# A change to a kernel

A Trainium2 kernel in Tile. Each change is traced through the code before it is run; then its result is given, and at the end why.

## The inputs

From the reference program:

~~~python
D_MODEL = 1024
BATCH = 1
SEQ = 2048
DEPTH = 1
DN_HEADS = 8
DN_HEAD_DIM = 128
DN_WIDTH = DN_HEADS * DN_HEAD_DIM
DN_CONV = 3
DN_CHUNK = 64
HY_WIDTH = 1024
HY_CONV = 3
HY_POS_DIM = 33
HY_FILTER_HIDDEN = 64
HY_MIN_DECAY = 3.07
HY_MAX_DECAY = 15.35
NORM_EPS = 1e-6
IN_SIZES = (3 * DN_WIDTH, DN_WIDTH, 2 * DN_HEADS, 2 * DN_HEADS,
            3 * HY_WIDTH, HY_WIDTH, 2 * D_MODEL)
IN_WIDTH = 4 * DN_WIDTH + 4 * DN_HEADS + 4 * HY_WIDTH + 2 * D_MODEL
kernel_name = "hybrid_gdn_hyena_parallel_encoder"
_drawn_inputs = setup_inputs
def setup_inputs(seed: int = 0) -> dict:
    key = jax.random.key(seed)
    ks = jax.random.split(key, 24)
    f32 = jnp.float32
    nrm = lambda k, shape, scale: jax.random.normal(k, shape, f32) * scale
    Dp = DEPTH
    x = jax.random.normal(ks[0], (BATCH, SEQ, D_MODEL), f32)
    norm_in_w = 1.0 + nrm(ks[1], (Dp, D_MODEL), 0.02)
    w_in = nrm(ks[2], (Dp, D_MODEL, IN_WIDTH), D_MODEL ** -0.5)
    dn_conv_w = nrm(ks[3], (Dp, DN_CONV, 3 * DN_WIDTH), DN_CONV ** -0.5)
    dn_a_log = jnp.log(jax.random.uniform(ks[4], (Dp, 2, DN_HEADS), f32, 1.0, 16.0))
    dt = jnp.exp(jax.random.uniform(ks[5], (Dp, 2, DN_HEADS), f32, math.log(1e-3), math.log(1e-1)))
    dn_dt_bias = dt + jnp.log(-jnp.expm1(-dt))
    dn_norm_w = 1.0 + nrm(ks[6], (Dp, DN_HEAD_DIM), 0.02)
    hy_conv_w = nrm(ks[7], (Dp, HY_CONV, 3 * HY_WIDTH), HY_CONV ** -0.5)
    hy_w1 = nrm(ks[8], (Dp, HY_POS_DIM, HY_FILTER_HIDDEN), HY_POS_DIM ** -0.5)
    hy_b1 = nrm(ks[9], (Dp, HY_FILTER_HIDDEN), 0.02)
    hy_w2 = nrm(ks[10], (Dp, HY_FILTER_HIDDEN, HY_FILTER_HIDDEN), HY_FILTER_HIDDEN ** -0.5)
    hy_b2 = nrm(ks[11], (Dp, HY_FILTER_HIDDEN), 0.02)
    hy_w3 = nrm(ks[12], (Dp, HY_FILTER_HIDDEN, 2 * HY_WIDTH), 0.1 * HY_FILTER_HIDDEN ** -0.5)
    hy_freq = 1.0 + nrm(ks[13], (Dp, HY_FILTER_HIDDEN), 0.02)
    base_decay = jnp.log(jnp.linspace(HY_MIN_DECAY, HY_MAX_DECAY, HY_WIDTH, dtype=f32))
    hy_log_decay = jnp.tile(base_decay, 2)[None, :] + nrm(ks[14], (Dp, 2 * HY_WIDTH), 0.05)
    hy_bias = nrm(ks[15], (Dp, HY_WIDTH), 0.1)
    w_dn_out = nrm(ks[16], (Dp, DN_WIDTH, D_MODEL), DN_WIDTH ** -0.5)
    w_hy_out = nrm(ks[17], (Dp, HY_WIDTH, D_MODEL), HY_WIDTH ** -0.5)
    w_out = nrm(ks[18], (Dp, D_MODEL, D_MODEL), D_MODEL ** -0.5)
    norm_out_w = 1.0 + nrm(ks[19], (D_MODEL,), 0.02)
    return {"x": x, "norm_in_w": norm_in_w, "w_in": w_in, "dn_conv_w": dn_conv_w,
            "dn_a_log": dn_a_log, "dn_dt_bias": dn_dt_bias, "dn_norm_w": dn_norm_w,
            "hy_conv_w": hy_conv_w, "hy_w1": hy_w1, "hy_b1": hy_b1, "hy_w2": hy_w2,
            "hy_b2": hy_b2, "hy_w3": hy_w3, "hy_freq": hy_freq, "hy_log_decay": hy_log_decay,
            "hy_bias": hy_bias, "w_dn_out": w_dn_out, "w_hy_out": w_hy_out, "w_out": w_out,
            "norm_out_w": norm_out_w}
def setup_inputs(seed=0):
    import zlib
    import numpy as np
    out = dict(_drawn_inputs(seed))
    spreads = {}
    factors = {'norm_in_w': 3.9,
     'dn_norm_w': 64.0,
     'hy_b1': 7.012,
     'hy_b2': 6.454,
     'hy_freq': 8.0,
     'norm_out_w': 8.045,
     'dn_a_log': 3.807,
     'dn_dt_bias': 2.7}
    for name, (base, spread) in spreads.items():
        noise = np.random.default_rng([zlib.crc32(name.encode()), seed]).standard_normal(out[name].shape)
        drawn = base * np.exp(spread * noise) if base else spread * noise
        out[name] = __import__('jax').numpy.asarray(drawn.astype(out[name].dtype))
    for name, factor in factors.items():
        out[name] = (out[name] * factor).astype(out[name].dtype)
    return out
~~~

## The kernel

This version passes the check below. Parts that the changes do not touch are left out, as marked.

~~~python
import math
from contextlib import ExitStack
from functools import partial
import numpy as np
import concourse.bacc as _bacc
import concourse.bass as bass
import concourse.tile as _tile
from concourse import mybir
from concourse.bass_utils import run_bass_kernel_spmd as _run
F32 = mybir.dt.float32
F32R = mybir.dt.float32r
AF = mybir.ActivationFunctionType
ALU = mybir.AluOpType
AX = mybir.AxisListType
PSUM = bass.MemoryType.PSUM
DRAM = bass.MemoryType.DRAM
L = 2048
D = 1024
H = 8
# ... lines 20 to 27 stand in the diff
    h = ((u + 0x7FF + ((u >> 12) & 1)) & np.uint32(0xFFFFF000)).view(np.float32)
    return [h, v - h]
def _fft_consts():
# ... lines 31 to 44 left out
    mi = np.zeros((32, 2, 64, 64, 2))
# ... lines 46 to 102 left out
    w3 = g(hy_w3)[0]
# ... lines 104 to 125 left out
def many(g, n):
    for i, _ in enumerate(g):
        if i % n == n - 1:
            yield
def pace(g, n, m):
    k = 0
    for i, _ in enumerate(g):
# ... lines 133 to 135 left out
class Ring:
    def __init__(self, pool, n, shape, dt, name):
        self.t = [pool.tile(shape, dt, name=f"{name}{i}") for i in range(n)]
        self.i = 0
    def next(self):
        t = self.t[self.i % len(self.t)]
        self.i += 1
        return t
class K:
    def __init__(self, nc, tc, A, out):
        self.nc, self.tc, self.A, self.out = nc, tc, A, out
        self.filler = iter(())
        self.later = []
    def load(self, out, in_):
        self.nc.sync.dma_start(out=out, in_=in_)
    def store(self, out, in_):
        self.nc.sync.dma_start(out=out, in_=in_)
    def split(self, h, l, src, eng_h=None, eng_l=None):
        nc = self.nc
        if eng_h == "act":
            nc.scalar.activation(h, src, AF.Copy)
        else:
            (eng_h or nc.vector).tensor_copy(h, src)
        (eng_l or nc.gpsimd).tensor_tensor(l, src, h.bitcast(F32), op=ALU.subtract)
    def mm3(self, ps, ah, al, bh, bl, first=True, last=True):
        nc = self.nc
        nc.tensor.matmul(ps, lhsT=ah, rhs=bh, start=first, stop=False)
        nc.tensor.matmul(ps, lhsT=ah, rhs=bl, start=False, stop=False)
        nc.tensor.matmul(ps, lhsT=al, rhs=bh, start=False, stop=last)
    def consts(self, pool, dram):
        nc, A = self.nc, self.A
        t = pool.tile([128, 6, 128], F32, name="masks")
        self.load(t, A["masks"])
        self.ms = [t[:, 0], t[:, 2]]
# ... lines 170 to 175 stand in the diff
        nc = self.nc
        P, N = y.shape
        k = pool.tile([P, N], F32, name="rk", tag=f"rk{P}")
# ... lines 179 to 188 left out
    def filt_hidden(self, pp, hd_dram):
        nc, tc, A = self.nc, self.tc, self.A
        N = 256
        with tc.tile_pool(name="fh", bufs=1, side="right") as cp:
# ... lines 193 to 206 left out
            for ck in range(L * 2 // N + 1):
# ... lines 208 to 216 left out
                if prev is not None:
                    p2 = pp.tile([128, N], F32, name="p2", tag="fb")
                    nc.tensor.matmul(p2, lhsT=w2, rhs=prev, start=True, stop=True)
                    y2 = cp.tile([128, N], F32, name="y2")
# ... lines 221 to 224 left out
                    for d in range(2):
                        ps_, cs = slice(64 * d, 64 * d + 64), slice(32 * d, 32 * d + 32)
# ... lines 227 to 232 left out
    def filt_taps(self, pp, hd_dram, rk_dram):
        nc, tc, A = self.nc, self.tc, self.A
        N = 256
        with tc.tile_pool(name="ft", bufs=1, side="right") as cp:
# ... lines 237 to 242 left out
            self.split(fkh, fkl, fk)
            prev = None
            for i in range(4 * 32 + 1):
                if i < 4 * 32:
# ... lines 247 to 253 stand in the diff
                        self.split(w3h, w3l, w3)
                        ld = cp.tile([128, N], F32, name="ld")
                        for r in range(4):
                            self.load(ld[32 * r:32 * r + 32], A["ld"][r % 2:r % 2 + 1, cs].broadcast_to([32, N]))
                        nc.scalar.activation(ld, ld, AF.Exp)
                    hd = cp.tile([128, 128], F32, name="hd", bufs=2)
                    self.load(hd, hd_dram[:, 128 * p:128 * p + 128])
                    hh = cp.tile([128, 128], F32R, name="hh", bufs=2)
                    hl = cp.tile([128, 128], F32R, name="hl", bufs=2)
# ... lines 263 to 274 stand in the diff
                    fl = cp.tile([128, N], F32R, name="fl", bufs=2)
                    self.split(fh, fl, f)
                if prev is not None:
# ... lines 278 to 284 stand in the diff
                    prev = (p, cs, fh, fl)
                yield
    def filt_freq(self, pp, rk_dram, kf_dram):
# ... lines 288 to 301 stand in the diff
                    h = cp.tile([128, N], F32R, name="h")
                    l = cp.tile([128, N], F32R, name="l")
# ... lines 304 to 310 stand in the diff
                    self.store(kf_dram[qs, :, qcs], ev)
                if i < 4 * 32:
                    prev = (s, cs, m, h, l)
                yield
    def conv_freq(self, pp, ru_dram, kf_dram, r2_dram):
        nc, tc, A = self.nc, self.tc, self.A
        sl = lambda t: t.rearrange("a (b s) c -> (a b) s c", s=32)
        ru, r2 = sl(ru_dram), sl(r2_dram)
        lo, hi = slice(0, 64), slice(64, 128)
        with tc.tile_pool(name="cf", bufs=2) as cp:
            prev = None
            for i in range(65):
                if i < 64:
                    s, c = i // 2, i % 2
                    cs = slice(512 * c, 512 * c + 512)
                    T = lambda n, dt=F32, b=1: cp.tile([128, 512], dt, name=n, bufs=b)
# ... lines 327 to 329 left out
                    raw = T("raw", b=2)
# ... lines 331 to 336 left out
                    else:
                        nc.gpsimd.memset(kk[:, 1], 0.0)
                        self.load(kk[lo, 0], kf_dram[s, lo, cs])
                        self.load(kk[64:65, 0], kf_dram[s, 64:65, cs])
                        self.load(kk[65:128, 0], kf_dram[s, 1:64, cs])
                        self.load(kk[1:64, 1], kf_dram[s, 65:128, cs])
                        self.load(kk[65:128, 1], kf_dram[s, 65:128, cs])
                    h, l = T("h", F32R, 3), T("l", F32R, 3)
# ... lines 345 to 351 stand in the diff
                    nc.gpsimd.tensor_tensor(y2, y2, kk[:, 1], op=ALU.mult)
                    nc.gpsimd.tensor_tensor(y, y, y2, op=ALU.add)
                    yh, yl = T("h", F32R, 3), T("l", F32R, 3)
                    self.split(yh, yl, y, eng_h="act", eng_l=nc.vector)
                if prev is not None:
# ... lines 357 to 363 stand in the diff
                    prev = (s, cs, m, yh, yl)
                yield
    def conv_back(self, pp, r2_dram, xz_dram, yg_dram):
        nc, tc, A = self.nc, self.tc, self.A
        with tc.tile_pool(name="cb", bufs=1) as cp:
            fi = cp.tile([128, 64], F32, name="fi")
            self.load(fi, A["fi"])
            for cb in range(8):
                xz = cp.tile([128, L], F32, name="xz")
                self.load(xz, xz_dram[cb])
# ... lines 374 to 380 stand in the diff
                        nc.tensor.matmul(ps[:, j], lhsT=r[:, j], rhs=fi, start=True, stop=True)
                    nc.vector.tensor_tensor(v(y), ps.rearrange("p a (u n) -> p (a u) n", n=32), v(xz), op=ALU.mult)
                    if g == 3:
                        self.store(yg_dram[cb], y)
                    yield
    def prep_h(self, xp, pp, nw, q):
        nc, A = self.nc, self.A
        ts_ = slice(256 * q, 256 * q + 256)
        S = [128, 4, 256]
# ... lines 390 to 399 left out
        ps = pp.tile([128, 256], F32, name="ss")
# ... lines 401 to 403 left out
        nc.scalar.activation(rb, ps, AF.Sqrt, scale=1.0 / D, bias=self.eps)
        nc.vector.reciprocal(rb, rb)
        for i in range(2):
            ks = slice(4 * i, 4 * i + 4)
# ... lines 408 to 411 left out
    def start(self, sz_dram):
        tc, A = self.tc, self.A
        with tc.tile_pool(name="x", bufs=1, side="right") as xp, tc.tile_pool(name="xw", bufs=4, side="right") as wp, \
                tc.tile_pool(name="xpp", bufs=2, space=PSUM) as pp, tc.tile_pool(name="xpj", bufs=3, space=PSUM) as pj:
# ... lines 416 to 418 left out
            for q in range(4):
# ... lines 420 to 423 left out
                if q < 2:
                    w.append(self.load_w(wp, A["wb"][24 + 2 * q + 1]))
                if q:
                    for h in range(4):
                        self.z_out(xp, h, q - 1, self.proj(pj, w[h], q - 1), sz_dram)
            for h in range(4):
# ... lines 430 to 447 stand in the diff
        ts_ = slice(512 * q, 512 * q + 512)
        for k in range(8):
            self.mm3(ps, w[0][:, k], w[1][:, k], self.hh[:, k, ts_], self.hl[:, k, ts_], k == 0, k == 7)
            if k in (2, 5, 7):
                next(self.filler, None)
# ... lines 453 to 459 left out
        nc.scalar.activation(out, ps, AF.Copy, scale=cw[:, 1:2])
# ... lines 461 to 472 left out
    def quarters(self, wp, pp, pool, src, cw, tag, done, w=None):
# ... lines 474 to 485 left out
    def hyena_in(self, wp, pp, tp, ru_dram, xz_dram):
        nc, tc, A = self.nc, self.tc, self.A
        cw = self.chy
        with tc.tile_pool(name="hy", bufs=1) as hp:
# ... lines 490 to 518 left out
                    pt = tp.tile([128, 4, 128], F32, name="pt")
# ... lines 520 to 524 left out
                    pt = tp.tile([128, 4, 128], F32, name="pt")
                    for j in range(4):
                        nc.tensor.matmul(pt[:, j], lhsT=fau[:, j % 2], rhs=ut[g // 2][:, 2 * (g % 2) + j // 2], start=True, stop=True)
                    ev = hp.tile([128, 4, 128], F32, name="ev", bufs=2)
# ... lines 529 to 557 left out
    def gates_in(self, pp, tp):
        nc, tc, A = self.nc, self.tc, self.A
        with tc.tile_pool(name="ba", bufs=2, side="right") as dp:
            raw = dp.tile([128, 8, 32], F32, name="baw", bufs=1)
# ... lines 562 to 567 left out
            for q in range(4):
                ps = pp.tile([64, 512], F32, name="pjb", tag="pj")
                for k in range(8):
                    for i, h in enumerate((self.hh, self.hl)):
# ... lines 572 to 574 left out
                bt = dp.tile([64, 512], F32, name="bt")
                nc.scalar.activation(bt, ps, AF.Copy)
# ... lines 577 to 588 stand in the diff
        with tc.tile_pool(name="di", bufs=2) as dp:
            def sums(h, j, sq, q):
                ps = tp.tile([128, 4], F32, name="pss", tag="pt")
                for c in range(4):
                    nc.tensor.matmul(ps[:, c:c + 1], lhsT=sq[:, 128 * c:128 * c + 128], rhs=self.ones[:, 0:1], start=True, stop=True)
# ... lines 594 to 596 left out
            def turn(h, r, q):
# ... lines 598 to 600 left out
                v = dp.tile([128, 4, 128], F32, name="sq")
                nc.vector.tensor_tensor(v, ps, self.kn[:, h, 4 * q:4 * q + 4].rearrange("p (a b) -> p a b", b=1).broadcast_to([128, 4, 128]), op=ALU.mult)
                put(h, 1, q, v)
                if q == 3:
                    ready(h)
# ... lines 606 to 615 stand in the diff
                put(h, (2, 0)[j], q, r.rearrange("p (c t) -> p c t", c=4))
                sq = dp.tile([128, 512], F32, name="sq")
                nc.gpsimd.tensor_tensor(sq, r, r, op=ALU.mult)
                self.later.append(partial(sums, h, j, sq, q))
            for h in range(H):
# ... lines 621 to 628 left out
    def gates_out(self, wp, pp, gt_dram):
        nc, tc, A = self.nc, self.tc, self.A
        with tc.tile_pool(name="go", bufs=2) as dp:
            for b in range(16):
                w = self.load_w(wp, A["wb"][64 + b])
                for q in range(4):
                    ps = self.proj(pp, w, q)
                    th = dp.tile([128, 512], F32, name="th")
                    nc.scalar.activation(th, ps, AF.Tanh, scale=0.5)
                    self.store(gt_dram[b, :, 512 * q:512 * q + 512], th)
    def gates_small(self, dp, pba):
        nc, A = self.nc, self.A
        V = nc.vector
        S = [128, NCH, 16]
# ... lines 643 to 647 left out
        nc.scalar.activation(e, e, AF.Exp, scale=-1.0)
# ... lines 649 to 652 left out
        V.tensor_tensor(self.beta, m, r, op=ALU.mult)
# ... lines 654 to 661 left out
        nc.scalar.activation(e, e, AF.Exp, scale=-1.0)
# ... lines 663 to 676 left out
        nc, A = self.nc, self.A
# ... lines 678 to 686 left out
    def delta_scalars(self, pool):
        S = [128, NCH, 16]
        self.mhalf = pool.tile([128, NCH], F32, name="mhalf")
# ... lines 690 to 696 stand in the diff
    def key_scalars(self, pool, h, j):
        nc = self.nc
        s = self.ss[:, j, h]
        nc.vector.tensor_scalar(s, s, EPS, None, op0=ALU.add)
# ... lines 701 to 703 left out
        rk = pool.tile([128, NCH], F32, name="rk")
        nc.vector.reciprocal(rk, s)
# ... lines 706 to 712 stand in the diff
        for g in range(4):
            cs = slice(4 * g, 4 * g + 4)
            col = lambda t, d: t[:, cs, 8 * d + h:8 * d + h + 1].broadcast_to(S4)
            kq, pk = [], []
            for n, i in (("ka", 0), ("qa", 2)):
                t = P.tile(S4, F32, name=n)
                self.load(t, kvq[h][cs, :, i].rearrange("c p t -> p c t"))
                kq.append(t)
            yield
            for r, n in enumerate("ab"):
                t = pp.tile(S4, F32, name="pk" + n, tag="f" + n)
                for j in range(4):
# ... lines 725 to 731 stand in the diff
                nc.tensor.matmul(pd, lhsT=self.ms[d], rhs=gm, start=True, stop=True)
                e = gm
                nc.scalar.activation(e, pd, AF.Exp)
                o = P.tile(S4, F32, name="co")
                nc.gpsimd.tensor_tensor(o, e, col(self.an, d), op=ALU.mult)
# ... lines 737 to 758 stand in the diff
            n = 31 - j
            t = P.tile([128, 240], F32, name="tm")
            tv = t[:, :n * j].rearrange("p (a b) -> p a b", b=j)
            nc.vector.tensor_tensor(tv, x[:, j + 1:, j:j + 1].broadcast_to([128, n, j]),
                                    x[:, j:j + 1, :j].broadcast_to([128, n, j]), op=ALU.mult)
            nc.vector.tensor_tensor(x[:, j + 1:, :j], x[:, j + 1:, :j], tv, op=ALU.add)
            if j % 3 == 0:
                yield
        nc.gpsimd.affine_select(x, x, pattern=[[1, 32], [-1, 32]], compare_op=ALU.is_gt, fill=0.0,
                                base=0, channel_multiplier=0)
# ... lines 769 to 847 stand in the diff
            for d in range(2):
                h, c = at(n, d)
                a = P.tile([128, 3, 128], F32, name=f"kvq{d}", bufs=3)
                self.load(a, kvq[h][c])
                b = P.tile([128, 2, 128], F32, name=f"ep{d}", bufs=3)
# ... lines 853 to 862 left out
        def finish(h, g, o, msq):
            cs = slice(4 * g, 4 * g + 4)
# ... lines 865 to 871 left out
            ps = pp.tile([128, 4, 128], F32, name="tr", tag="tr")
# ... lines 873 to 952 left out
        for _ in fin:
            pass
    def evac(self, o, i):
        self.ne = getattr(self, "ne", 0) + 1
        if self.ne % 2:
            self.nc.scalar.activation(o, i, AF.Copy)
        else:
# ... lines 960 to 970 stand in the diff
        N = ts_.stop - ts_.start
        r = []
        for cb in range(8):
            f = rp.tile([128, N], F32, name="rf", bufs=2)
            self.load(f, src[cb, :, ts_])
# ... lines 976 to 980 left out
    def dn_out(self, w, pp, og_dram, gt_dram, mh_dram):
        nc, tc = self.nc, self.tc
        with tc.tile_pool(name="ro", bufs=2) as rp:
            yield
            for q in range(4):
                ts_ = slice(512 * q, 512 * q + 512)
                r = self.rows(rp, og_dram, ts_, 10)
                for b in range(8):
                    gt = rp.tile([128, 512], F32, name="gt")
# ... lines 990 to 997 stand in the diff
            for _ in self.filler:
                pass
    def hy_out(self, wy, wo, pp, yg_dram, gt_dram, mh_dram):
        nc, tc, A = self.nc, self.tc, self.A
        N = 256
        with tc.tile_pool(name="rh", bufs=2) as rp:
            nw = rp.tile([128, D], F32, name="now", bufs=1)
            self.load(nw, A["nout"].broadcast_to([128, D]))
            def last(t, mh, ml):
                ts_ = slice(128 * t, 128 * t + 128)
                os_ = slice(128 * (t % 2), 128 * (t % 2) + 128)
                x = rp.tile([128, D], F32, name="x")
                self.load(x, A["x"][ts_])
                sq = rp.tile([128, 2], F32, name="sq")
                for c in range(2):
# ... lines 1013 to 1020 stand in the diff
                r = rp.tile([128, 1], F32, name="r")
                nc.vector.tensor_tensor(r, sq[:, 0:1], sq[:, 1:2], op=ALU.add)
                nc.scalar.activation(r, r, AF.Sqrt, scale=1.0 / D, bias=self.eps)
# ... lines 1024 to 1027 left out
            for e in range(L // N + 1):
                if e < L // N:
                    ts_ = slice(N * e, N * e + N)
                    r = self.rows(rp, yg_dram, ts_, 10)
                    mh = rp.tile([128, 8, N], F32R, name="mh")
                    ml = rp.tile([128, 8, N], F32R, name="ml")
                    for b in range(8):
                        gt = rp.tile([128, N], F32, name="gt")
# ... lines 1036 to 1044 stand in the diff
                if prev:
                    for t in range(2):
                        last(2 * (e - 1) + t, *prev)
                prev = (mh, ml)
    def run(self):
        nc, tc, A = self.nc, self.tc, self.A
        with tc.tile_pool(name="dr", bufs=1, space=DRAM) as dr, tc.tile_pool(name="c", bufs=1) as cp:
            T = lambda n, *s: dr.tile(list(s), F32, name=n)
            ru, rk, r2 = T("ru", 32, 128, D), T("rk", 32, 128, D), T("r2", 32, 128, D)
# ... lines 1054 to 1063 stand in the diff
            with ExitStack() as right:
                with tc.tile_pool(name="hT", bufs=1) as hp:
                    self.hh = hp.tile([128, 8, L], F32R, name="hh")
                    self.hl = hp.tile([128, 8, L], F32R, name="hl")
# ... lines 1068 to 1074 stand in the diff
                                    yield from self.filt_freq(fp, rk, kf)
                                self.filler = pace(filter1(), 3, 4)
                                self.hyena_in(wp, pp, tp, ru, xz)
                                for _ in self.filler:
                                    pass
                            self.delta_scalars(right.enter_context(tc.tile_pool(name="sc", bufs=1, side="right", **rt)))
# ... lines 1081 to 1087 stand in the diff
                        P = right.enter_context(tc.tile_pool(name="ch", bufs=1, side="right", **rt))
                        cps = right.enter_context(tc.tile_pool(name="chp", bufs=1, space=PSUM, **rt))
                        self.filler = many(self.chain(P, cps, kvq, ep, sz, og), 2)
                        self.gates_out(wp, pp, gt)
                        for _ in self.filler:
# ... lines 1093 to 1099 stand in the diff
                        yield from self.conv_back(fp, r2, xz, yg)
                    g = self.dn_out(w, pp, og, gt[0:8], mh)
                    next(g)
                    self.filler = conv()
# ... lines 1104 to 1110 stand in the diff
def kernel(**inputs):
    arrays = {**_arrange(**inputs), **_consts()}
    nc = _bacc.Bacc("TRN2", target_bir_lowering=False, num_devices=1)
    A = {n: nc.dram_tensor(f"in_{n}", list(a.shape), mybir.dt.from_np(a.dtype), kind="ExternalInput").ap()
# ... lines 1115 to 1120 left out
~~~

## The check

Each version is built for the chip and then run in the instruction-level simulator with its race detector on. The run must end, and the outputs must be finite and agree with the reference within bounds. A version can fail by a data race, a semaphore race, a deadlock, NaN or inf, wrong values, a read of memory that it has not written, or a refusal by the build. The simulator fills memory that was never written with NaN and refuses most reads of bytes that still belong to an earlier tile. Tile gives a tile its slot at its first write; tiles of one tag take their slots in the order in which the code first writes them, while other ready work may be reordered; a deadlock over slots is found when the kernel is built.

## Change 1, to the kernel above

~~~diff
--- before.py
+++ after.py
@@ -20,8 +20,8 @@
 NCH = 16
 EPS = 1e-6
 TWO_PI = 2.0 * math.pi
-CBLK = [[(slice(0, 64), slice(32, 128)), (slice(64, 96), slice(96, 128))],
-        [(slice(64, 128), slice(0, 96)), (slice(32, 64), slice(0, 32))]]
+PAIRS = [((0, 1), (2, 3)), ((1, 0), (3, 2))]
+HALF = (slice(0, 64), slice(64, 128))
 def _split(v):
     v = np.asarray(v, np.float32)
     u = v.view(np.uint32)
@@ -170,6 +170,8 @@
         self.mi = [t[:, 1], t[:, 3]]
         self.ones = t[:, 4]
         self.ident = t[:, 5]
+        self.fold = pool.tile([128, 64], F32, name="fold")
+        nc.vector.tensor_tensor(self.fold, self.ident[:, :64], self.ident[:, 64:], op=ALU.add)
         self.eps = pool.tile([128, 1], F32, name="eps")
         nc.vector.memset(self.eps, EPS)
     def sin(self, pool, y):
@@ -247,7 +249,7 @@
                     c, p = i // 32, i % 32
                     cs = slice(N * c, N * c + N)
                     if p == 0:
-                        w3 = cp.tile([128, N], F32, name="w3", tag="f")
+                        w3 = cp.tile([128, N], F32, name="w3", tag="f", bufs=2)
                         self.load(w3, A["w3"][:, cs])
                         w3h = cp.tile([128, N], F32R, name="w3h")
                         w3l = cp.tile([128, N], F32R, name="w3l")
@@ -263,12 +265,12 @@
                     self.split(hh, hl, hd)
                     pf = pp.tile([128, N], F32, name="pf", tag="fa")
                     self.mm3(pf, hh, hl, w3h, w3l)
-                    wn = cp.tile([128, N], F32, name="wn")
+                    wn = cp.tile([128, N], F32, name="wn", bufs=2)
                     nc.scalar.activation(wn, ld, AF.Exp, scale=tn[:, p:p + 1])
-                    f = cp.tile([128, N], F32, name="f")
+                    f = cp.tile([128, N], F32, name="f", bufs=2)
                     nc.vector.tensor_tensor(f, pf, wn, op=ALU.mult)
                     if p == 0:
-                        hb = cp.tile([1, N], F32, name="hb", tag="wn")
+                        hb = cp.tile([1, N], F32, name="hb", tag="wn", bufs=2)
                         self.load(hb, A["hb"][:, cs])
                         nc.vector.tensor_tensor(f[0:1], f[0:1], hb, op=ALU.add)
                     fh = cp.tile([128, N], F32R, name="fh", bufs=2)
@@ -278,7 +280,7 @@
                     qp, qcs, qh, ql = prev
                     pk = pp.tile([128, N], F32, name="pk", tag="fb")
                     self.mm3(pk, fkh, fkl, qh, ql)
-                    ev = cp.tile([128, N], F32, name="ev")
+                    ev = cp.tile([128, N], F32, name="ev", bufs=2)
                     nc.scalar.activation(ev, pk, AF.Copy)
                     self.store(rk_dram[qp, :, qcs], ev)
                 if i < 4 * 32:
@@ -288,14 +290,14 @@
         nc, tc, A = self.nc, self.tc, self.A
         rk = rk_dram.rearrange("a (b s) c -> (a b) s c", s=32)
         N = 256
-        with tc.tile_pool(name="kf", bufs=2, side="right") as cp:
+        with tc.tile_pool(name="kf", bufs=4, side="right") as cp:
             prev = None
             for i in range(4 * 32 + 1):
                 if i < 4 * 32:
                     s, c = i // 4, i % 4
                     cs = slice(N * c, N * c + N)
                     if c == 0:
-                        m = cp.tile([128, 2, 128], F32R, name="m")
+                        m = cp.tile([128, 2, 128], F32R, name="m", bufs=2)
                         nc.gpsimd.dma_start(out=m, in_=A["mbi"][s, :, 0:2])
                     raw = cp.tile([128, N], F32, name="raw")
                     self.load(raw, rk[:, s, cs])
@@ -304,7 +306,7 @@
                     self.split(h, l, raw)
                 if prev is not None:
                     qs, qcs, qm, qh, ql = prev
-                    pk = pp.tile([128, N], F32, name="pk", tag="fb")
+                    pk = pp.tile([128, N], F32, name="pk", tag="fa" if i % 2 else "fb")
                     self.mm3(pk, qm[:, 0], qm[:, 1], qh, ql)
                     ev = cp.tile([128, N], F32, name="ev")
                     nc.scalar.activation(ev, pk, AF.Copy)
@@ -345,7 +347,7 @@
                     self.split(h, l, raw, eng_l=nc.vector)
                     px = pp.tile([128, 512], F32, name="px", tag="fa")
                     self.mm3(px, m[:, 0], m[:, 1], h, l)
-                    y, y2 = T("y"), T("y2")
+                    y, y2 = T("y", b=2), T("y2", b=2)
                     nc.scalar.activation(y2[lo], px[hi], AF.Copy, scale=-1.0)
                     nc.scalar.activation(y2[hi], px[lo], AF.Copy)
                     nc.vector.tensor_tensor(y, px, kk[:, 0], op=ALU.mult)
@@ -357,7 +359,7 @@
                     qs, qcs, qm, qh, ql = prev
                     pi = pp.tile([128, 512], F32, name="pi", tag="fb")
                     self.mm3(pi, qm[:, 2], qm[:, 3], qh, ql)
-                    ev = cp.tile([128, 512], F32, name="ev", bufs=1)
+                    ev = cp.tile([128, 512], F32, name="ev")
                     nc.scalar.activation(ev, pi, AF.Copy)
                     self.store(r2[:, qs, qcs], ev)
                 if i < 64:
@@ -374,7 +376,7 @@
                 y = cp.tile([128, L], F32, name="y")
                 v = lambda t: t.rearrange("p (n b) -> p b n", b=64)[:, 16 * g:16 * g + 16]
                 for g in range(4):
-                    r = cp.tile([128, 8, 128], F32, name="r", bufs=2)
+                    r = cp.tile([128, 8, 128], F32, name="r", bufs=4)
                     self.load(r, r2_dram[8 * g:8 * g + 8, :, 128 * cb:128 * cb + 128].rearrange("a p c -> p a c"))
                     ps = pp.tile([128, 8, 64], F32, name="py", tag="fa")
                     for j in range(8):
@@ -430,18 +432,19 @@
                 self.z_out(xp, h, 3, self.proj(pj, w[h], 3), sz_dram)
     def z_out(self, pool, h, q, ps, sz_dram):
         nc = self.nc
-        th = pool.tile([128, 512], F32, name="th", bufs=1)
-        nc.scalar.activation(th, ps, AF.Tanh, scale=0.5)
-        r = pool.tile([128, 512], F32, name="r", bufs=2)
-        nc.vector.scalar_tensor_tensor(r, th, 1.0, ps, op0=ALU.add, op1=ALU.mult)
+        r = pool.tile([128, 512], F32, name="th", bufs=2)
+        nc.scalar.activation(r, ps, AF.Tanh, scale=0.5)
+        nc.vector.scalar_tensor_tensor(r, r, 1.0, ps, op0=ALU.add, op1=ALU.mult)
         nc.vector.tensor_scalar(r, r, self.dnw, None, op0=ALU.mult)
         self.store(sz_dram[h, :, 512 * q:512 * q + 512], r)
     def load_w(self, wp, src):
-        raw = wp.tile([128, 8, 128], F32, name="wraw", bufs=1)
-        self.load(raw, src)
         wh = wp.tile([128, 8, 128], F32R, name="wh")
         wl = wp.tile([128, 8, 128], F32R, name="wl")
-        self.split(wh, wl, raw)
+        for i in range(2):
+            ks = slice(4 * i, 4 * i + 4)
+            raw = wp.tile([128, 4, 128], F32, name="wraw", bufs=1)
+            self.load(raw, src[:, ks])
+            self.split(wh[:, ks], wl[:, ks], raw)
         return wh, wl
     def proj(self, pp, w, q):
         ps = pp.tile([128, 512], F32, name="pj")
@@ -577,12 +580,6 @@
                 for j in range(4):
                     nc.tensor.matmul(pba[:, 4 * q + j], lhsT=bt[:, 128 * j:128 * j + 128], rhs=i2, start=True, stop=True)
             self.gates_small(dp, pba)
-            for d in range(2):
-                ds_ = slice(8 * d, 8 * d + 8)
-                for m, o in ((self.mi[d], self.eg), (self.ms[d], self.es), (self.ones, self.gt)):
-                    ps = tp.tile([128, NCH, 8], F32, name="cs", tag="pt")
-                    nc.tensor.matmul(ps, lhsT=m, rhs=self.g[:, :, ds_], start=True, stop=True)
-                    nc.scalar.activation(o[:, :, ds_], ps, AF.Exp)
     def delta_in(self, wp, pp, tp, kvq, sz_dram, ready):
         nc, tc, A = self.nc, self.tc, self.A
         cw = self.cdn
@@ -606,10 +603,9 @@
             def put(h, w, q, t):
                 self.store(kvq[h][4 * q:4 * q + 4, :, w].rearrange("c p t -> p c t"), t)
             def done(h, j, q, o):
-                th = dp.tile([128, 512], F32, name="th", bufs=1)
-                nc.scalar.activation(th, o, AF.Tanh)
-                r = dp.tile([128, 512], F32, name="r")
-                nc.vector.scalar_tensor_tensor(r, th, 1.0, o, op0=ALU.add, op1=ALU.mult)
+                r = dp.tile([128, 512], F32, name="th")
+                nc.scalar.activation(r, o, AF.Tanh)
+                nc.vector.scalar_tensor_tensor(r, r, 1.0, o, op0=ALU.add, op1=ALU.mult)
                 if j == 2:
                     self.later.append(partial(turn, h, r, q))
                     return
@@ -690,7 +686,7 @@
         self.nc.vector.memset(self.mhalf, -0.5)
         self.phalf = pool.tile([128, NCH], F32, name="phalf")
         self.nc.vector.memset(self.phalf, 0.5)
-        for n in ("beta", "g", "eg", "gt", "an", "es"):
+        for n in ("beta", "g", "an"):
             setattr(self, n, pool.tile(S, F32, name=n))
         self.ss = pool.tile([128, 2, H, NCH], F32, name="ss")
         self.kn = pool.tile([128, H, NCH], F32, name="kn")
@@ -706,7 +702,7 @@
         for d in range(2):
             an = self.an[:, :, 8 * d + h]
             nc.vector.scalar_tensor_tensor(an, self.beta[:, :, 8 * d + h], -1.0, rk, op0=ALU.mult, op1=ALU.mult)
-    def corr(self, P, pp, h, kvq, dg, cdr, ep):
+    def corr(self, P, pp, h, kvq, dg, c32, c64, ep):
         nc = self.nc
         S4 = [128, 4, 128]
         blk = lambda b: slice(32 * b, 32 * b + 32)
@@ -725,7 +721,7 @@
                     nc.tensor.matmul(t[:, j], lhsT=kq[0][:, j], rhs=kq[r][:, j], start=True, stop=True)
                 pk.append(t)
             for d in range(2):
-                gm = P.tile(S4, F32, name="gm")
+                gm = P.tile(S4, F32, name="gm", bufs=2)
                 nc.gpsimd.tensor_tensor(gm, self.mi[d].rearrange("p (a b) -> p a b", a=1).broadcast_to(S4), col(self.g, d), op=ALU.mult)
                 yield
                 pd = pp.tile(S4, F32, name="pd", tag="fc")
@@ -737,22 +733,25 @@
                 nc.vector.tensor_tensor(o, pk[0], o, op=ALU.mult)
                 od = P.tile([128, 4, 32], F32, name="od")
                 for b in range(4):
-                    nc.gpsimd.tensor_copy(od[blk(b)], o[blk(b), :, blk(b)])
+                    nc.scalar.activation(od[blk(b)], o[blk(b), :, blk(b)], AF.Copy)
                 self.store(dg[d, cs].rearrange("c b j i -> (b j) c i"), od)
-                for rs, ks in CBLK[d]:
-                    self.store(cdr[d, rs, cs, ks], o[rs, :, ks])
+                for u, v in PAIRS[d]:
+                    self.store(c32[blk(u), cs, blk(v)], o[blk(u), :, blk(v)])
+                self.store(c64[HALF[d], cs, HALF[1 - d]], o[HALF[d], :, HALF[1 - d]])
                 sg = 1 - 2 * d
                 nc.gpsimd.affine_select(e, e, pattern=[[0, 4], [sg, 128]], compare_op=ALU.is_ge, fill=0.0,
                                         base=0, channel_multiplier=-sg)
                 nc.vector.tensor_tensor(e, pk[1], e, op=ALU.mult)
                 self.store(ep[d, cs, :, 1].rearrange("c p i -> p c i"), e)
                 yield
-    def invert32(self, P, dg, iv):
+    def invert32(self, P, dg, nf, tf):
         nc = self.nc
         lt = P.tile([128, 32, 32], F32, name="lt")
         x = P.tile([128, 32, 32], F32, name="xi")
-        for d, t in ((0, lt), (1, x)):
-            self.load(t[64 * d:64 * d + 64], dg[d].rearrange("c b j i -> (c b) j i"))
+        lanes = lambda t, p: t.rearrange("c (a p) r s -> p (c a) (r s)", p=2)[p]
+        for v in range(4):
+            d, p = v // 2, v % 2
+            self.load((lt, x)[d][32 * v:32 * v + 32].rearrange("p a b -> p (a b)"), lanes(dg[d], p))
         nc.vector.tensor_copy(x[0:64], lt[0:64].rearrange("p a b -> p b a"))
         yield
         for j in range(1, 31):
@@ -769,79 +768,106 @@
         nc.gpsimd.memset(x.rearrange("p a b -> p (a b)")[:, 0:1024:33], 1.0)
         xt = P.tile([128, 32, 32], F32, name="xt", tag="lt")
         nc.vector.tensor_copy(xt, x.rearrange("p a b -> p b a"))
-        for w, t in ((0, x), (1, xt)):
-            self.store(iv[w].rearrange("d c b r s -> (d c b) (r s)"), t.rearrange("p a b -> p (a b)"))
+        for v in range(4):
+            d, p = v // 2, v % 2
+            f = lambda t: t[32 * v:32 * v + 32].rearrange("p a b -> p (a b)")
+            self.store(lanes(nf[p ^ d], p), f((xt, x)[d]))
+            if p == d:
+                self.store(lanes(tf, p), f((x, xt)[d]))
         yield
-    def invert(self, P, pp, E, D64, iv, cdr, ep):
+    def invert(self, P, pp, Z, nf, tf, c32, c64, ep):
         nc = self.nc
         blk = lambda b: slice(32 * b, 32 * b + 32)
-        lo, hi = slice(0, 64), slice(64, 128)
-        for n in range(8):
-            d, g = n % 2, n // 2
+        pairs = PAIRS[0] + PAIRS[1]
+        lo, hi = HALF
+        G, ptw, p2w, T = Z
+        for g in range(4):
             cs = slice(4 * g, 4 * g + 4)
-            Ed, Dd = E[d], D64.next()
-            s64, t64 = (lo, hi) if d == 0 else (hi, lo)
-            prs = ((0, 1), (2, 3)) if d == 0 else ((1, 0), (3, 2))
-            Cd = P.tile([128, 4, 128], F32, name="C", bufs=2)
-            for rs, ks in CBLK[d]:
-                self.load(Cd[rs, :, ks], cdr[d, rs, cs, ks])
-            Ec, Dc = [P.tile([128, 4, 32], F32, name=n_) for n_ in ("Ec", "Dc")]
-            for t, w in ((Ec, 1 - d), (Dc, d)):
-                self.load(t, iv[w, d, cs].rearrange("c b r s -> (b r) c s"))
-            yield
-            for b in range(4):
-                nc.gpsimd.tensor_copy(Ed[blk(b), :, blk(b)], Ec[blk(b)])
-            for b in ((0, 1), (2, 3))[d]:
-                nc.gpsimd.tensor_copy(Dd[blk(b), :, 32 * (b % 2):32 * (b % 2) + 32], Dc[blk(b)])
-            pt = P.tile([128, 4, 32], F32, name="pt")
-            for s, t in prs:
-                ps = pp.tile([128, 4, 32], F32, name="l32", tag="lv")
-                for c in range(4):
-                    nc.tensor.matmul(ps[blk(t), c], lhsT=Cd[blk(s), c, blk(t)], rhs=Dc[blk(s), c], start=True, stop=True)
-                self.evac(pt[blk(t)], ps[blk(t)])
-            yield
-            for i, (s, t) in enumerate(prs):
-                ps = pp.tile([128, 4, 32], F32, name="l32", tag="lv")
-                for c in range(4):
-                    nc.tensor.matmul(ps[blk(s), c], lhsT=pt[blk(t), c], rhs=Ec[blk(t), c], start=True, stop=True)
-                self.evac(Ed[blk(s), :, blk(t)], ps[blk(s)])
-                if i == d:
-                    ps = pp.tile([128, 4, 32], F32, name="l32", tag="lv")
-                    for c in range(4):
-                        nc.tensor.matmul(ps[blk(t), c], lhsT=Ec[blk(t), c], rhs=pt[blk(t), c], start=True, stop=True)
-                    self.evac(Dd[blk(t), :, 32 * d:32 * d + 32], ps[blk(t)])
-            yield
-            p2 = P.tile([128, 4, 64], F32, name="p2")
+            Ca, Cb = [P.tile([128, 4, 128], F32, name=n) for n in ("Ca", "Cb")]
+            Dm, Em, Sm = [P.tile([128, 4, 32], F32, name=n) for n in ("Dm", "Em", "Sm")]
+            self.load(Ca, c32[:, cs])
+            self.load(Cb, c64[:, cs])
+            for t, f in ((Dm, tf), (Em, nf[1]), (Sm, nf[0])):
+                self.load(t, f[cs].rearrange("c b r s -> (b r) c s"))
+            yield
+            ps = pp.tile([128, 4, 32], F32, name="l32", tag="lv")
+            for c in range(4):
+                nc.tensor.matmul(ps[:, c], lhsT=Ca[:, c], rhs=Dm[:, c], start=True, stop=True)
+            for s, t in pairs:
+                self.evac(ptw[blk(t), :, blk(s)], ps[blk(t)])
+            for b, m in enumerate((Sm, Em, Em, Sm)):
+                self.evac(G[blk(b), :, blk(b)], m[blk(b)])
+            for b, m in enumerate((Em, Sm, Sm, Em)):
+                self.evac(T[blk(b), :, blk(b % 2)], m[blk(b)])
+            yield
+            ps = pp.tile([128, 4, 32], F32, name="l32", tag="lv")
+            for c in range(4):
+                nc.tensor.matmul(ps[:, c], lhsT=ptw[:, c], rhs=Em[:, c], start=True, stop=True)
+            for b, t, v in ((0, G, 1), (3, G, 2), (1, T, 0), (2, T, 1)):
+                self.evac(t[blk(b), :, blk(v)], ps[blk(b)])
+            yield
             ps = pp.tile([128, 4, 64], F32, name="l64", tag="lv")
             for c in range(4):
-                nc.tensor.matmul(ps[t64, c], lhsT=Cd[s64, c, t64], rhs=Dd[s64, c], start=True, stop=True)
-            self.evac(p2[t64], ps[t64])
+                nc.tensor.matmul(ps[:, c], lhsT=G[:, c], rhs=self.fold, start=True, stop=True)
+            D64 = P.tile([128, 4, 64], F32, name="D64")
+            self.evac(D64, ps)
             yield
             ps = pp.tile([128, 4, 64], F32, name="l64", tag="lv")
             for c in range(4):
-                nc.tensor.matmul(ps[s64, c], lhsT=p2[t64, c], rhs=Ed[t64, c, t64], start=True, stop=True)
-            self.evac(Ed[s64, :, t64], ps[s64])
-            self.store(ep[d, cs, :, 0].rearrange("c p i -> p c i"), Ed)
-            yield
-    def delta_prep(self, pp, kvq, dg, cdr, ep, iv, ready):
+                nc.tensor.matmul(ps[:, c], lhsT=Cb[:, c], rhs=D64[:, c], start=True, stop=True)
+            self.evac(p2w[hi, :, lo], ps[hi])
+            self.evac(p2w[lo, :, hi], ps[lo])
+            yield
+            ps = pp.tile([128, 4, 64], F32, name="l64", tag="lv")
+            for c in range(4):
+                nc.tensor.matmul(ps[:, c], lhsT=p2w[:, c], rhs=T[:, c], start=True, stop=True)
+            X = P.tile([128, 4, 64], F32, name="X")
+            self.evac(X, ps)
+            for d in range(2):
+                a, b = HALF[d], HALF[1 - d]
+                o = ep[d, cs, :, 0].rearrange("c p i -> p c i")
+                self.store(o[a, :, a], G[a, :, a])
+                self.store(o[a, :, b], X[a])
+                self.store(o[b, :, b], T[b])
+            yield
+    def delta_prep(self, pp, kvq, dg, c32, c64, ep, nf, tf, ready):
+        nc = self.nc
         with self.tc.tile_pool(name="co", bufs=1, side="right") as P:
-            E = [P.tile([128, 4, 128], F32, name=f"E{d}") for d in range(2)]
-            D64 = Ring(P, 2, [128, 4, 64], F32, "D")
-            for t in E + D64.t:
-                self.nc.gpsimd.memset(t, 0.0)
+            Z = [P.tile([128, 4, 128], F32, name=n) for n in ("G", "ptw", "p2w")]
+            Z.append(P.tile([128, 4, 64], F32, name="T"))
+            for t in Z:
+                nc.gpsimd.memset(t, 0.0)
+            for t in c32 + c64:
+                for g in range(4):
+                    self.store(t[:, 4 * g:4 * g + 4], Z[0])
+            for h in range(H):
+                for d in range(2):
+                    b, a = HALF[1 - d], HALF[d]
+                    for g in range(4):
+                        self.store(ep[h][d, 4 * g:4 * g + 4, b, 0, a].rearrange("c p i -> p c i"), Z[0][b, :, a])
             none = iter(())
+            n = len(c32)
             for h in range(H + 2):
                 while h < H and h not in ready:
                     yield
-                gs = [self.corr(P, pp, h, kvq, dg[h % 2], cdr[h], ep[h]) if h < H else none,
-                      self.invert32(P, dg[(h - 1) % 2], iv[h - 1]) if 1 <= h <= H else none,
-                      self.invert(P, pp, E, D64, iv[h - 2], cdr[h - 2], ep[h - 2]) if h >= 2 else none]
+                i, j, k = h, h - 1, h - 2
+                gs = [self.corr(P, pp, i, kvq, dg[i % 2], c32[i % n], c64[i % n], ep[i]) if i < H else none,
+                      self.invert32(P, dg[j % 2], nf[j % 2], tf[j % 2]) if 0 <= j < H else none,
+                      self.invert(P, pp, Z, nf[k % 2], tf[k % 2], c32[k % n], c64[k % n], ep[k]) if k >= 0 else none]
                 while gs:
                     gs = [g for g in gs if next(g, 1) is None]
                     yield
     def chain(self, P, pp, kvq, ep, sz_dram, og_dram):
         nc = self.nc
         N = H * NCH
+        for n in ("eg", "gt", "es"):
+            setattr(self, n, P.tile([128, NCH, 16], F32, name=n))
+        for d in range(2):
+            ds_ = slice(8 * d, 8 * d + 8)
+            for m, o in ((self.mi[d], self.eg), (self.ms[d], self.es), (self.ones, self.gt)):
+                ps = pp.tile([128, NCH, 8], F32, name="cs", tag="tr")
+                nc.tensor.matmul(ps, lhsT=m, rhs=self.g[:, :, ds_], start=True, stop=True)
+                nc.scalar.activation(o[:, :, ds_], ps, AF.Exp)
         ops, kts = {}, {}
         at = lambda n, d: (n // NCH, n % NCH if d == 0 else NCH - 1 - n % NCH)
         def fetch(n):
@@ -960,11 +986,13 @@
             self.nc.vector.tensor_copy(o, i)
     def out_w(self, wp, src):
         nc = self.nc
-        raw = wp.tile([128, 8, 128], F32, name="oraw", bufs=1)
-        self.load(raw.rearrange("p a b -> p (a b)") if len(src.shape) == 2 else raw, src)
-        h = wp.tile([128, 8, 128], F32R, name="owh")
-        l = wp.tile([128, 8, 128], F32R, name="owl")
-        self.split(h, l, raw, eng_l=nc.vector)
+        h = wp.tile([128, D], F32R, name="owh")
+        l = wp.tile([128, D], F32R, name="owl")
+        for i in range(2):
+            ks = slice(512 * i, 512 * i + 512)
+            raw = wp.tile([128, 512], F32, name="oraw", bufs=1)
+            self.load(raw, src[:, ks])
+            self.split(h[:, ks], l[:, ks], raw, eng_l=nc.vector)
         return h, l
     def rows(self, rp, src, ts_, n):
         nc = self.nc
@@ -990,8 +1018,9 @@
                     self.load(gt, gt_dram[b, :, ts_])
                     ps = pp.tile([128, 512], F32, name="pj")
                     for k in range(8):
-                        self.mm3(ps, w[b][0][:, k], w[b][1][:, k], r[k][0], r[k][1], k == 0, k == 7)
-                        if k in (3, 7):
+                        ks = slice(128 * k, 128 * k + 128)
+                        self.mm3(ps, w[b][0][:, ks], w[b][1][:, ks], r[k][0], r[k][1], k == 0, k == 7)
+                        if k in (2, 5, 7):
                             next(self.filler, None)
                     nc.vector.scalar_tensor_tensor(gt, gt, 1.0, ps, op0=ALU.add, op1=ALU.mult)
                     self.store(mh_dram[b, :, ts_], gt)
@@ -1013,8 +1042,7 @@
                     cs = slice(512 * c, 512 * c + 512)
                     ps = pp.tile([128, 512], F32, name="pf")
                     for k in range(8):
-                        v = [i.rearrange("p a b -> p (a b)")[:, cs] for i in wo[k]]
-                        self.mm3(ps, mh[:, k, os_], ml[:, k, os_], v[0], v[1], k == 0, k == 7)
+                        self.mm3(ps, mh[:, k, os_], ml[:, k, os_], wo[k][0][:, cs], wo[k][1][:, cs], k == 0, k == 7)
                     nc.vector.scalar_tensor_tensor(x[:, cs], ps, 0.5, x[:, cs], op0=ALU.mult, op1=ALU.add)
                     jk = rp.tile([128, 512], F32, name="jk", bufs=1)
                     nc.scalar.activation(jk, x[:, cs], AF.Square, accum_out=sq[:, c:c + 1])
@@ -1036,9 +1064,10 @@
                         self.load(gt, gt_dram[b, :, ts_])
                         ex = rp.tile([128, N], F32, name="ex")
                         self.load(ex, mh_dram[b, :, ts_])
-                        ps = pp.tile([128, N], F32, name="pj")
+                        ps = pp.tile([128, 512], F32, name="pj")[:, :N]
                         for k in range(8):
-                            self.mm3(ps, wy[b][0][:, k], wy[b][1][:, k], r[k][0], r[k][1], k == 0, k == 7)
+                            ks = slice(128 * k, 128 * k + 128)
+                            self.mm3(ps, wy[b][0][:, ks], wy[b][1][:, ks], r[k][0], r[k][1], k == 0, k == 7)
                         nc.vector.scalar_tensor_tensor(gt, gt, 1.0, ps, op0=ALU.add, op1=ALU.mult)
                         nc.gpsimd.tensor_tensor(gt, gt, ex, op=ALU.add)
                         self.split(mh[:, b], ml[:, b], gt, eng_h="act", eng_l=nc.vector)
@@ -1054,10 +1083,10 @@
             xz, yg, og, sz = T("xz", 8, 128, L), T("yg", 8, 128, L), T("og", 8, 128, L), T("sz", 8, 128, L)
             mh, hd, gt, kf = T("mh", 8, 128, L), T("hd", 128, 4096), T("gt", 16, 128, L), T("kf", 32, 128, D)
             dg = [T(f"dg{i}", 2, NCH, 4, 32, 32) for i in range(2)]
+            nf, tf = [T(f"nf{i}", 2, NCH, 4, 32, 32) for i in range(2)], [T(f"tf{i}", NCH, 4, 32, 32) for i in range(2)]
+            c32, c64 = [[T(f"c{n}_{i}", 128, NCH, 128) for i in range(3)] for n in (32, 64)]
             kvq = [T(f"kvq{h}", NCH, 128, 3, 128) for h in range(H)]
             ep = [T(f"ep{h}", 2, NCH, 128, 2, 128) for h in range(H)]
-            ivd = [T(f"ivd{h}", 2, 2, NCH, 4, 32, 32) for h in range(H)]
-            cdr = [T(f"cdr{h}", 2, 128, NCH, 128) for h in range(H)]
             self.consts(cp, None)
             self.small_inputs(cp)
             rt = dict(reuse_waits="tile")
@@ -1068,7 +1097,7 @@
                     self.start(sz)
                     with tc.tile_pool(name="w", bufs=2, **rt) as wp, tc.tile_pool(name="pj", bufs=3, space=PSUM, **rt) as pp:
                         with tc.tile_pool(name="tp", bufs=1, space=PSUM, **rt) as tp:
-                            with tc.tile_pool(name="fp1", bufs=1, space=PSUM, **rt) as fp:
+                            with tc.tile_pool(name="fp1", bufs=2, space=PSUM, **rt) as fp:
                                 def filter1():
                                     yield from self.filt_hidden(fp, hd)
                                     yield from self.filt_taps(fp, hd, rk)
@@ -1081,7 +1110,7 @@
                             self.gates_in(pp, tp)
                             with tc.tile_pool(name="fp2", bufs=1, space=PSUM, **rt) as fp:
                                 ready = set()
-                                self.filler = many(self.delta_prep(fp, kvq, dg, cdr, ep, ivd, ready), 2)
+                                self.filler = many(self.delta_prep(fp, kvq, dg, c32, c64, ep, nf, tf, ready), 2)
                                 self.delta_in(wp, pp, tp, kvq, sz, ready.add)
                                 for _ in self.filler:
                                     pass
@@ -1093,7 +1122,7 @@
                             pass
                         right.close()
             with tc.tile_pool(name="ow", bufs=14, **rt) as wp:
-                w = [self.out_w(wp, A["wdn"][b]) for b in range(8)]
+                w = [self.out_w(wp, A["wdn"][b].rearrange("p a b -> p (a b)")) for b in range(8)]
                 with tc.tile_pool(name="opj", bufs=3, space=PSUM, **rt) as pp, tc.tile_pool(name="ofp", bufs=2, space=PSUM, **rt) as fp:
                     def conv():
                         yield from self.conv_freq(fp, ru, kf, r2)
@@ -1104,7 +1133,7 @@
                     for _ in g:
                         pass
             with tc.tile_pool(name="ow2", bufs=16, **rt) as wp:
-                wy = [self.out_w(wp, A["why"][b]) for b in range(8)]
+                wy = [self.out_w(wp, A["why"][b].rearrange("p a b -> p (a b)")) for b in range(8)]
                 wo = [self.out_w(wp, A["wo"][:, k]) for k in range(8)]
                 with tc.tile_pool(name="opj2", bufs=4, space=PSUM, **rt) as pp:
                     self.hy_out(wy, wo, pp, yg, gt[8:16], mh)
~~~

### Trace

**Step 1. Hunks in order.**
- `CBLK` goes; `PAIRS`, `HALF` come.
- `consts`: new `fold` [128,64].
- `filt_taps`: tags `f`, `wn`, `ev` get 2 slots.
- `filt_freq`: pool bufs 4, `m` at 2; `pk` alternates `fa`/`fb`.
- `conv_freq`: `y`, `y2`, `ev` at 2. `conv_back`: `r` at 4.
- `z_out`, `done`: `th` and `r` merge in tag `th`. `load_w`: raw in halves.
- `gates_in`: the eg/es/gt block moves to `chain`, PSUM tag `tr`.
- `corr`: packed DRAM `c32`, `c64`; `od` by ACT; `gm` at 2.
- `invert32`: new lane order, DRAM `nf`, `tf`.
- `invert`: both directions together, persistent `G`, `ptw`, `p2w`, `T`.
- `delta_prep`: zero fills, rotating buffers.
- `out_w`: 2-D halves; its users slice 2-D. `dn_out` draws filler three times.
- `run`: new DRAM tiles, `fp1` bufs 2.

**Step 2. `fold`.** `self.ident[:, :64]` and `self.ident[:, 64:]` are SBUF operands both starting at partition 0, so VectorE has no quadrant mismatch. The sum gives fold[p,i]=1 where p mod 64 = i. `self.ident = t[:, 5]` stands just above, after the load of `masks`.

**Step 3. PSUM banks.** Is `fp1` with bufs=2 too large? Printed tags there are `fa` and `fb`: 4 banks. `fp2` already lives beside the same `pj` and `tp` with `fa`, `fb`, `fc`, `lv` at bufs=1, also 4. With `pj` 3 and `tp` 1 that makes 8. Some lines of `filt_hidden` are left out; no printed line adds a third tag. In `chain`, `cs` is [128,16,8] fp32 = 512 B in the existing `tr` tag, so no bank is added. `opj2` changes to a [128,512] tile cut to `[:, :N]`, still one bank.

**Step 4. Tags and slots.** Can `w3` (tag `f`, 2 slots) block `f`? `w3` ends with its split, before the first `f`; `hb` ends before the next `wn`. For `th` in `di`: trip j=2 keeps `r` for `turn`, as the old `r` tag with the pool's 2 slots did, and the sequence of tiles is the same. The tanh now writes the slot first, and `scalar_tensor_tensor(r, r, 1.0, ps, ...)` works in place elementwise with at most one PSUM input. `z_out` gives bufs=2, matching that pool's default. The place where `later` is emptied is left out; the held tile and its capacity are those of the old `r`. `filt_freq` keeps `m` of trip 4s+3 until trip 4s+4 while the new `m` is loaded: two live, two slots. `qh`, `ql` live two trips against 4 slots.

**Step 5. `corr` stores.** d=0: c32 blocks (0,1), (2,3), c64 rows 0:64 cols 64:128. d=1: blocks (1,0), (3,2), c64 rows 64:128 cols 0:64. They are disjoint. Everything else comes from `self.store(t[:, 4 * g:4 * g + 4], Z[0])`, g=0..3, covering all 16 chunks of each of 3+3 tensors. `Z[0]` is memset before those stores. Thus `Ca` and `Cb` read only written bytes.

**Step 6. Lanes.** "c (a p) r s -> p (c a) (r s)" picks b=2a+p; strides c 4096 and a 2048 merge, giving [32,1024]. v=0,1 fill lt[0:64]; v=2,3 fill x[64:128]; the copy fills x[0:64]. The inversion is per partition, so lane order is free. At the end, d=0 has x transposed, xt native; d=1 the reverse. Call these T_d and N_d. Stores: `nf[p ^ d]` takes `(xt, x)[d]`: nf[0] has N0 on even b and N1 on odd; nf[1] has N1 on even and N0 on odd. `tf` (p==d) has T0 on even and T1 on odd. All four blocks are covered in each.

**Step 7. `invert` by blocks.** Dm=(T0,T1,T0,T1), Em=(N1,N0,N1,N0), Sm=(N0,N1,N0,N1).
- First product, rows t=1: C0[0,1]ᵀ·T0; rows t=0: C1[1,0]ᵀ·T1. These are the old `pt` values. `ptw[blk(t), :, blk(s)]` stores them.
- Second, rows s=0: ptw[1,0]ᵀ·Em1=N0, the old E0[0,1]; rows 1 use Em0=N1, giving E1[1,0].
- G: N0, N0, N1, N1 on the diagonal, with E0[0,1] and E1[3,2]. T: N1, N1, N0, N0, with E1[1,0] and E0[2,3].
- Gᵀ·fold: row m<64 gets G[i,m], row m≥64 gets G[64+i,m], the transposes needed as D64.
- Cbᵀ·D64: hi rows use C0[lo,hi], lo rows C1[hi,lo]. p2wᵀ·T: lo rows use T[hi]=E0 hi-hi, hi rows use T[lo]=E1 lo-lo.

Does a stale value survive in a zero block? Each group rewrites exactly the same blocks of G, ptw, p2w and T, so the memset zeros remain. Zeros multiply finite loaded values.

**Step 8. `ep` coverage.** d=0: (lo,lo) G, (lo,hi) X, (hi,hi) T; the zero store has b=hi, a=lo. d=1: (hi,hi) G, (hi,lo) X, (lo,lo) T; the zero store has b=lo, a=hi. All quarters are written before `chain` loads `ep`. The destination `ep[h][d, 4g:4g+4, b, 0, a]` rearranges to [64,4,64], matching `Z[0][b, :, a]`.

**Step 9. Rotation.** At h=5: corr writes c32[2], dg[1]; invert32 reads dg[0], writes nf[0], tf[0]; invert reads nf[1], tf[1], c32[0]. At h=9 only invert(7) runs, on nf[1], c32[1]. No overlap inside a round; across rounds the DRAM tiles carry tracked dependencies.

**Step 10. PSUM neighbours.** `evac` alternates ACT and VectorE on one `lv` bank. The Trainium skill's PSUM page makes two engines in one bank × quadrant a collision error; automatic same-bank dependencies within a tile serialise these. Matmuls with start=True per `c` fill separate columns and none accumulates, so clearing bits costs nothing. `od` by ACT copies 32 partitions from quadrant starts, SBUF to SBUF.

**Step 11. Moved scalars.** `eg`, `gt`, `es` are written at the head of `chain`, before its fetches; `corr` and `key_scalars` use only `g`, `an`, `beta`. `self.g` stays in the still-open `sc`. Some lines of `gates_small` and `chain` are left out; printed lines show no earlier reader.

**Step 12. Weights and space.** `out_w` receives 2-D sources each time: wdn and why rearranged, wo sliced as the old 2-D case. Column 128k+m equals [:,k,m]. In the delta phase `co` grows about 4 KiB; wraw, th/r and sc shrink about 7 KiB. In the conv phase cf adds 6 KiB and oraw saves 2; the full total cannot be formed from the printed lines.

**Step 13. Weighing.** No fault was met. The riskiest new access is the full 128-row read of `Ca`/`Cb` and the untouched quarter of `ep`, closed by the zero stores in `delta_prep`. What remains open is unseen space in the conv phase and unseen tags. A pass is expected.

Verdict before the run: it passes the check (chance of passing: 82 in 100).

### Result

The version passed the check.

## Why change 1 passed

A near version read memory that it had not written, or went out of bounds:

~~~text
RuntimeError: Attempt to read data for psum tensor pj_34226 (id: 2100) accessed memory that's potentially conflicting with
  - pj_33851 (line 1019, 
~~~

From that version to this one:

~~~diff
--- before.py
+++ after.py
@@ -1068,5 +1068,5 @@
                         for k in range(8):
                             ks = slice(128 * k, 128 * k + 128)
-                        self.mm3(ps, wy[b][0][:, ks], wy[b][1][:, ks], r[k][0], r[k][1], k == 0, k == 7)
+                            self.mm3(ps, wy[b][0][:, ks], wy[b][1][:, ks], r[k][0], r[k][1], k == 0, k == 7)
                         nc.vector.scalar_tensor_tensor(gt, gt, 1.0, ps, op0=ALU.add, op1=ALU.mult)
                         nc.gpsimd.tensor_tensor(gt, gt, ex, op=ALU.add)
@@ -1124,5 +1124,5 @@
             with tc.tile_pool(name="ow", bufs=14, **rt) as wp:
                 w = [self.out_w(wp, A["wdn"][b].rearrange("p a b -> p (a b)")) for b in range(8)]
-                with tc.tile_pool(name="opj", bufs=3, space=PSUM) as pp, tc.tile_pool(name="ofp", bufs=2, space=PSUM) as fp:
+                with tc.tile_pool(name="opj", bufs=3, space=PSUM, **rt) as pp, tc.tile_pool(name="ofp", bufs=2, space=PSUM, **rt) as fp:
                     def conv():
                         yield from self.conv_freq(fp, ru, kf, r2)
~~~

The output projection in `hy_out` was rewritten: `ps` is now `[:, :N]` of a [128,512] tile, with new `ks` slices in its loop. It holds because `self.mm3(ps, wy[b][0][:, ks], ...)` stands inside `for k in range(8)`. All eight slices contribute, 24 matmuls in all, and at `k == 0` the first carries `start=True`.

In the near version that call stood after the loop. It ran once, with k=7, so `first` was False: three matmuls, none with a start flag. They add to whatever the bank holds. The Trainium skill's PSUM page gives the rule: a matmul without `first_mm` accumulates where the written-bit is set. The message fits: a read for psum tensor `pj_34226` met bytes of the earlier `pj_33851`. Line 1019, which it names for the second, is `ps = pp.tile([128, 512], F32, name="pj")` in `dn_out`. The first has the later number and fits a `hy_out` tile, whose accumulation reads the bank without a start; the rest of the text is cut off. Seven of eight products would have been lost as well (not run separately). The repair also adds `**rt` to the pools `opj` and `ofp`; that line gives the `hy_out` matmuls no start flag, and the two edits were not run apart.

The packed `delta_prep` data, where stale blocks could have entered, is kept right by the zero stores from `Z[0]` and by each group rewriting the same blocks. This rests on the code.

On a chip. No chip run of this version is shown, and a pass in the simulator leaves that open.

The trace in hindsight. The forecast was right. Steps 5 to 9 decided it: zero stores, block algebra, `ep` quarters and rotation all recount correctly. In step 4, "z_out gives bufs=2, matching that pool's default" holds for `di`, the pool spoken of there, which is opened with `bufs=2`. The printed calls of `z_out`, in `start`, pass `xp`, opened as `name="x", bufs=1`; there the explicit `bufs=2` decides. The `hy_out` accumulation, where the near version broke, got only "still one bank" in step 3 and the column identity in step 12; its start flag was not followed. Steps 3, 4, 11 and 12 leaned partly on left-out lines; the pass settles the open space and tag doubts for the build.

To carry over. When operand slicing in an accumulating matmul loop is rewritten, check that the matmul still stands inside the loop and that the trip with `k == 0` reaches it with its start flag.
